# A change to a kernel

A Trainium2 kernel in raw Bass. Each change is traced through the code before it is run; then its result is given, and at the end why.

## The inputs

From the reference program:

~~~python
D_MODEL = 1024
BATCH = 1
SEQ = 512
DEPTH = 1
DEC_BATCH = 1
DEC_SEQ = 1024
PAST_LEN = 128
D_RNN = 1280
N_LRU_BLOCKS = 8
LRU_BLOCK = D_RNN // N_LRU_BLOCKS
LRU_C = 8.0
LRU_CONV_W = 4
LRU_CONV_PAD = (2, 1)
HEAD_DIM = 128
N_HEADS = D_MODEL // HEAD_DIM
N_KV_HEADS = 2
GROUP = N_HEADS // N_KV_HEADS
WINDOW = 128
BLOCK = 128
N_BUCKETS = 32
MAX_DISTANCE = 128
Q_DIM = N_HEADS * HEAD_DIM
KV_DIM = N_KV_HEADS * HEAD_DIM
D_FF = 3 * D_MODEL
FFN_CONV_W = 3
FFN_CONV_PAD = (1, 1)
ALPHA = (2.0 * DEPTH) ** 0.25
BETA = (8.0 * DEPTH) ** -0.25
LN_EPS = 1e-5
NEG_INF = -1e30
SPLIT_SIZES = (D_RNN, D_RNN, Q_DIM, KV_DIM, KV_DIM, D_MODEL, D_MODEL)
SPLIT_IDX = tuple(sum(SPLIT_SIZES[:i + 1]) for i in range(len(SPLIT_SIZES) - 1))
D_IN = sum(SPLIT_SIZES)
V_OFF = 2 * D_RNN + Q_DIM + KV_DIM
kernel_name = "hybrid_rglru_swa_encoder"
~~~

The reference program's inputs, by name, type and shape:

~~~text
x_prompt: float32 [1, 512, 1024]
x_sample: float32 [1, 1024, 1024]
rel_table: float32 [32, 8]
w_in: float32 [1, 1024, 6144]
b_in: float32 [1, 6144]
w_lru_conv: float32 [1, 4, 1280]
b_lru_conv: float32 [1, 1280]
w_rg_a: float32 [1, 2, 8, 160, 160]
b_rg_a: float32 [1, 2, 8, 160]
w_rg_x: float32 [1, 2, 8, 160, 160]
b_rg_x: float32 [1, 2, 8, 160]
lru_lambda: float32 [1, 2, 1280]
w_lru_out: float32 [1, 1280, 1024]
attn_sink: float32 [1, 8]
w_attn_out: float32 [1, 1024, 1024]
w_o: float32 [1, 1024, 1024]
b_o: float32 [1, 1024]
ln1_g: float32 [1, 1024]
ln1_b: float32 [1, 1024]
w_up: float32 [1, 1024, 6144]
b_up: float32 [1, 6144]
w_ffn_conv: float32 [1, 3, 6144]
b_ffn_conv: float32 [1, 6144]
w_down: float32 [1, 3072, 1024]
b_down: float32 [1, 1024]
ln2_g: float32 [1, 1024]
ln2_b: float32 [1, 1024]
~~~

## The kernel

This version passes the check below. Parts that the changes do not touch are left out, as marked.

~~~python
import math
from contextlib import ExitStack, contextmanager
import numpy as np
import concourse.bass as bass
from concourse import mybir
F32 = mybir.dt.float32
F32R = mybir.dt.float32r
ALU = mybir.AluOpType
ACT = mybir.ActivationFunctionType
P = 128
D_MODEL = 1024
KD = D_MODEL // P
# ... lines 13 to 34 left out
SEQS = (1024, 512)
NAMES = ("x_sample", "x_prompt")
TMAX = max(SEQS)
# ... lines 38 to 82 left out
for _q in range(len(SEQS)):
# ... lines 84 to 89 left out
    USE.append(_use)
    TOTAL.append(_count)
def use(q, phase, n, g=0):
    return USE[q][phase, n] + (SLOT.count(SLOT[n]) * g if phase == "mlp" else 0)
def build(nc, A, out):
    ctx = ExitStack()
    with ctx:
        base = 16512
        spot = [base]
        def place(name, shape, dtype=F32, at=None):
            size = int(np.prod(shape[1:])) * 4
            if at is None:
                at = spot[0]
                spot[0] = at + (size + 127) // 128 * 128
                assert spot[0] <= 229344, (name, spot[0])
            return nc.alloc_sbuf_tensor_at(name, shape, dtype, offset=at)
        def part(start):
            spot[0] = start
# ... lines 108 to 113 left out
        at_gs = spot[0]
        gs_raw = place("gs_raw", [96, GATEW])
        gs = place("gs", [96, GATEW], F32R)
        at_x = spot[0]
        wide = [place(f"X{n}", [P, KD, TMAX], F32R) for n in "HL"]
        turn = spot[0]
        decay_p = small[:, 0:2 * RT]
        decay_n = small[:, 2 * RT:4 * RT]
        q_bias = small[:, 4 * RT:4 * RT + HEADS]
        sm = 4 * RT + HEADS
        lam_t = [small[:, 160 + 2 * RT * i:160 + 2 * RT * (i + 1)] for i in range(4)]
        part(at_x)
        narrow = [place(f"X{n}1", [P, KD, SEQS[1]], F32R) for n in "HL"]
        x_in1 = place("x_in1", [P, KD, SEQS[1]])
        part(at_x + 32 * 1024)
        narrow_yr = [place(f"YR{n}1", [P, RT - BLOCKS, SEQS[1]], F32R) for n in "HL"]
        part(at_x + 44 * 1024)
        lanes = [place(f"W{i}", [P, 2, SLAB], F32R) for i in (5, 6)]
        part(turn + 64 * 1024)
        x_in = [place("x_in", [P, KD, TMAX]), x_in1]
        X = [wide, narrow]
        part(turn)
        u_raw = place("u_raw", [P, TMAX + 4])
        u = [place(f"u{i}", [P, TMAX]) for i in range(2)]
        u_head = place("u_head", [P, TMAX], F32R)
        u_tail = place("u_tail", [P, TMAX], F32R)
        u_stack = place("u_stack", [96, TMAX], F32R)
        at_sig = spot[0]
        sig = [place(f"sig{i}", [P, TMAX]) for i in range(4)]
        tau = [[place(f"tau{n}{i}", [P, TMAX]) for i in range(2)] for n in range(2)]
        sq = place("sq", [P, TMAX])
        gelu_g = place("gelu_g", [P, TMAX])
        sig_rest = place("sig_rest", [P, TMAX])
        ur = place("ur", [P, TMAX])
        ur_head = place("ur_head", [P, TMAX], F32R)
        ur_tail = place("ur_tail", [P, TMAX], F32R)
        gelu_gr = place("gelu_gr", [P, TMAX])
        sigr = [place(f"sigr{i}", [P, TMAX]) for i in range(4)]
        part(at_sig)
        onehot = place("onehot", [33, RELW])
        rel_tab = place("rel_tab", [33, HEADS * P])
        rel_row = place("rel_row", [P, HEADS, RELW])
        part(turn)
        QH = place("QH", [P, GROUP, TMAX], F32R)
        QL = place("QL", [P, GROUP, TMAX], F32R)
        KH = place("KH", [P, TMAX], F32R)
        KL = place("KL", [P, TMAX], F32R)
        VH = place("VH", [P, TMAX // P, P], F32R)
        VL = place("VL", [P, TMAX // P, P], F32R)
        qkv = [place(f"qkv{i}", [P, TMAX]) for i in range(2)]
        bias = place("bias", [P, GROUP, BAND])
        probs = [place(f"probs{i}", [P, GROUP, BAND]) for i in range(2)]
        PTH = place("PTH", [P, 3, CH], F32R)
        PTL = place("PTL", [P, 3, CH], F32R)
        AOH = [place(f"AOH{i}", [P, CH], F32R) for i in range(2)]
        AOL = [place(f"AOL{i}", [P, CH], F32R) for i in range(2)]
        mix_out = [place(f"mix_out{i}", [P, TMAX]) for i in range(2)]
        part(turn)
        AT = [[place(f"AT{n}", [P, KD, TMAX], F32R) for n in "HL"]]
        YR = [[place(f"YR{n}", [P, RT - BLOCKS, TMAX], F32R) for n in "HL"], narrow_yr]
        gate_in = [[place(f"gate_in{i}", [P, TMAX]) for i in range(2)]]
        z_out = [[place(f"z_out{i}", [P, TMAX]) for i in range(2)]]
        z_in = [[place(f"z_in{i}", [P, TMAX]) for i in range(2)]]
# ... lines 177 to 185 stand in the diff
        HH = place("HH", [P, FG, TMAX], F32R)
        HL = place("HL", [P, FG, TMAX], F32R)
        at_v = spot[0]
        v_raw = place("v_raw", [P, TMAX + 2])
        g_raw = place("g_raw", [P, TMAX + 2])
        v_conv = place("v_conv", [P, TMAX])
        g_conv = place("g_conv", [P, TMAX])
        squares = g_conv
        eps = small[:, 112:113]
        for i in range(2, 5):
            W.append(place(f"W{i}", [P, 2, D_MODEL], F32R))
        W += lanes
        part(at_v)
        g2 = place("g2", [P, D_MODEL])
        part(at_v + 2 * TMAX * 4)
        b2 = place("b2", [P, D_MODEL])
        part(at_h + 3 * TMAX * 4)
        g1_row = place("g1_row", [P, D_MODEL])
        part(at_h + (FG + 2) * TMAX * 4)
        down_row = place("down_row", [P, D_MODEL])
        b1_row = place("b1_row", [P, D_MODEL])
        for k in range(6):
            part(turn + 64 * 1024 + k * 8192 if k < 2 else at_h + (k - 2) * 8192)
            wo[0].append(place(f"wo{k}", [P, 2, D_MODEL], F32R))
        slabs = [W + z for z in wo]
        def half(q, slot, t):
            return slabs[q][slot][:, t, :]
        bo_row = acc[:, TMAX // P - 1, :]
        part(at_w)
        x_tok = [place(f"x_tok{i}", [P, SLAB])[:, 0:D_MODEL] for i in range(4)]
        part(at_gs)
        x1 = [place(f"x1{i}", [P, CH]) for i in range(2)]
        ps = ctx.enter_context(nc.psum_tensor("ps", [P, 8, CH], F32))
        def scratch(name, shape, dtype=F32):
            return nc.dram_tensor(name, shape, dtype).ap()
        w_split = scratch("w_split", (SLABS_SEQ, P, 2, SLAB))
        gs_dram = scratch("gs_dram", (BLOCKS, 96, GATEW))
        rel_dram = nc.dram_tensor("rel_dram", (HEADS, P, RELW), F32).ap()
        gate_dram = [scratch(f"gate_dram{q}", (16, P, T)) for q, T in enumerate(SEQS)]
        yh_dram = [scratch(f"yh_dram{q}", (RT, P, T)) for q, T in enumerate(SEQS)]
# ... lines 226 to 232 stand in the diff
            every = []
            def __init__(self, name):
                self.sem = sem(name)
                PerSeq.every.append(self.sem)
            def __getitem__(self, q):
                return self.sem
        def of_each(name):
            return [sem(f"{name}_{q}") for q in range(len(SEQS))]
        raw_in = [sem(f"raw_in{i}") for i in range(2)]
        stack_in = sem("stack_in")
        split_begun = sem("split_begun")
        w_saved = [sem(f"w_saved{i}") for i in range(5)]
        wo_saved = sem("wo_saved")
        gs_saved = sem("gs_saved")
        w_landed = [sem(f"w_landed{i}") for i in range(13)]
        split_done = sem("split_done")
        pool_step = sem("pool_step")
        slab_done = sem("slab_done")
        consts_in = sem("consts_in")
        consts_ready = sem("consts_ready")
        rel_mm = sem("rel_mm")
        rel_evac = sem("rel_evac")
        rel_stored = sem("rel_stored")
        exp_lam = sem("exp_lam")
        dve_step = sem("dve_step")
        act_step = sem("act_step")
        phase_end = sem("phase_end")
        x_landed = [sem(f"x_landed{i}") for i in range(KD // 2)]
        x_head_done = sem("x_head_done")
        x_split = sem("x_split")
        cleared = sem("cleared")
        pads_clear = of_each("pads_clear")
        proj_evac = of_each("proj_evac")
        gate_full = of_each("gate_full")
        gate_evac = of_each("gate_evac")
        raw_read = of_each("raw_read")
        u_split = of_each("u_split")
        stack_moved = of_each("stack_moved")
        rest_moved = of_each("rest_moved")
        conv_begun = of_each("conv_begun")
        input_gated = of_each("input_gated")
        decay_done = of_each("decay_done")
        q_ready = of_each("q_ready")
        root_done = of_each("root_done")
        scan_done = of_each("scan_done")
        y_ready = of_each("y_ready")
        y_stored = of_each("y_stored")
        mix_taken = PerSeq("mix_taken")
        mix_stored = [PerSeq(f"mix_stored{i}") for i in range(2)]
        qkv_evac = PerSeq("qkv_evac")
        qkv_split = PerSeq("qkv_split")
        bias_in = PerSeq("bias_in")
        v_turned = PerSeq("v_turned")
        v_split = PerSeq("v_split")
        scores_full = PerSeq("scores_full")
        scores_out = PerSeq("scores_out")
        shift_ready = PerSeq("shift_ready")
        exp_done = PerSeq("exp_done")
        probs_ready = PerSeq("probs_ready")
# ... lines 292 to 302 left out
        z_stored = [PerSeq(f"z_stored{i}") for i in range(2)]
        z_loaded = [PerSeq(f"z_loaded{i}") for i in range(2)]
        prod_taken = PerSeq("prod_taken")
# ... lines 306 to 350 left out
        def end_phase(eng, number, wait=True):
# ... lines 352 to 375 left out
        slab_at = {e: i for i, e in enumerate(order_lru)}
        proj_at = {e: i for i, e in enumerate([e for e in order_lru if e[0] != "gates"])}
        channel_at = {e[1:]: i for i, e in enumerate([e for e in order_lru if e[0] == "u"])}
        def feature_tile(h, jj):
            return BLOCKS + h if jj == REST_TILE else HALF * h + jj
        def behind_gates(h, jj):
            at = slab_at[("gates", h, jj)] + 1
            out = []
            while at < len(order_lru) and order_lru[at][0] != "gates":
                out.append(order_lru[at])
# ... lines 386 to 388 left out
        def out_before(q):
            return sum(T // P // 2 for T in SEQS[:q])
# ... lines 391 to 396 left out
        def stack_rests(eng, q, T, h, jj):
            eng.wait_ge(u_split[q], channel_at[(h, REST_TILE)] + 1)
            rows = slice(REST * jj, REST * (jj + 1))
            for n, src in enumerate((ur_head, ur_tail, ur_head)):
# ... lines 401 to 415 left out
        with nc.Block() as block:
            @block.sync
            def _(sp):
# ... lines 419 to 435 left out
                T = SEQS[0]
                width_of = [GATEW if e[0] == "gates" else D_MODEL for e in order_lru]
                for n, (kind, h, jj) in enumerate(order_lru):
# ... lines 439 to 483 left out
                T = SEQS[1]
                mlp_end = first_slab(0, "mlp") + 12 * (NG - 1) + 3
                last_gates = None
                for n, (kind, h, jj) in enumerate(order_lru):
# ... lines 488 to 526 left out
            def _(pool):
                order = Order(pool, pool_step)
                pool.sem_inc(split_done, 2)
                def split(s, slot, landed, width, saves):
# ... lines 531 to 535 left out
                    order(pool.tensor_scalar(half(0, slot, 0)[:, 0:width], raw[slot][:, 0:width], 1.0, 1.0, ALU.mult, ALU.mult))
                    return pool.tensor_tensor(half(0, slot, 1)[:, 0:width], raw[slot][:, 0:width],
                                              half(0, slot, 0)[:, 0:width].bitcast(F32), ALU.subtract)
                def split_stack(landed):
# ... lines 540 to 543 left out
                    order(pool.tensor_scalar(gs[:, :], gs_raw[:, :], 1.0, 1.0, ALU.mult, ALU.mult))
# ... lines 545 to 547 left out
                if True:
                    q, T = 0, SEQS[0]
                    s0 = first_slab(q, "lru")
                    gate = 0
                    for n, (kind, h, jj) in enumerate(order_lru):
# ... lines 553 to 568 left out
                    for k in range(KD):
# ... lines 570 to 577 left out
                        order(pool.tensor_scalar(head, raw[k % 2][:, 0:D_MODEL], 1.0, 1.0, ALU.mult, ALU.mult))
# ... lines 579 to 581 left out
                    def split_mlp(s, n, landed, free, saves):
# ... lines 583 to 588 left out
                        order(pool.tensor_scalar(half(0, slot, 0)[:, 0:D_MODEL], raw[n % 2][:, 0:D_MODEL], 1.0, 1.0, ALU.mult, ALU.mult))
# ... lines 590 to 606 left out
                q, T = 1, SEQS[1]
# ... lines 608 to 617 left out
            def _(pe):
# ... lines 619 to 621 left out
                def product(group, T, nk, lhs, rhs, ready=None):
                    last = None
                    for k in range(nk):
                        if ready:
                            ready(k)
                        for n, (wl, xl) in enumerate(((0, 0), (0, 1), (1, 0))):
# ... lines 628 to 643 left out
                for q, T in enumerate(SEQS):
# ... lines 645 to 655 left out
                    def gates(h, jj):
# ... lines 657 to 663 left out
                        for m in range(5):
# ... lines 665 to 668 left out
                            for i, (wl, xl) in enumerate(((0, 0), (0, 1), (1, 0))):
# ... lines 670 to 696 left out
                    for kv in range(KV):
# ... lines 698 to 725 left out
                        def scores(n, heads):
                            lo, hi = max(0, n - 1), min(nb, n + 2)
                            blk = kv * nb + n
                            for hd in heads:
# ... lines 730 to 734 left out
                                for i, (a, b) in enumerate(((QH, KH), (QH, KL), (QL, KH))):
# ... lines 736 to 738 left out
                        def mixture_gates(n, side):
# ... lines 740 to 747 left out
                            for k in range(KD):
                                for i, (wl, xl) in enumerate(((0, 0), (0, 1), (1, 0))):
# ... lines 750 to 770 left out
                        def mix_values(n):
# ... lines 772 to 776 left out
                            for i in range(hi - lo):
                                pe.wait_ge(pt_split[q], before + i + 1)
                                for j, (a, b) in enumerate(((VH, PTH), (VH, PTL), (VL, PTH))):
# ... lines 780 to 796 left out
                    for m in range(KD):
                        pe.wait_ge(prod_taken[q], m + 1)
# ... lines 799 to 803 left out
                    for m in range(KD):
                        pe.wait_ge(prod_taken[q], KD + m + 1)
# ... lines 806 to 811 left out
                    def mixed_out(tt, k):
                        pair = pair_of(tt)
                        for n, (wl, xl) in enumerate(((0, 0), (0, 1), (1, 0))):
# ... lines 815 to 827 left out
                    for k in range(KD):
                        slab_in(q, "w_o", k)
                        pe.wait_ge(mix_split[q], k + 3)
                        for tt in range(nt // 2):
                            if k == 0 and tt >= 2:
                                pe.wait_ge(prod_taken[q], 2 * KD + tt - 1)
# ... lines 834 to 836 left out
                    for tt in range(nt // 2, nt):
                        if tt >= 4:
                            pe.wait_ge(res_taken[q], tt - 3)
                        else:
                            pe.wait_ge(prod_taken[q], 2 * KD + tt - 1)
# ... lines 842 to 859 left out
                    def up_half(n, side):
# ... lines 861 to 864 left out
                        for k in range(KD):
# ... lines 866 to 870 left out
                            for i, (wl, xl) in enumerate(((0, 0), (0, 1), (1, 0))):
# ... lines 872 to 875 left out
                    def down_part(g, tt, kk):
# ... lines 877 to 879 left out
                        for n, (wl, xl) in enumerate(((0, 0), (0, 1), (1, 0))):
# ... lines 881 to 925 left out
                    if q + 1 < len(SEQS):
                        q += 1
                        for n in range(AHEAD):
                            pe.wait_ge(down_added[q - 1], nt * NG + n)
                            project(n, SEQS[q], "lru", n,
# ... lines 931 to 934 left out
            def _(act):
                order = Order(act, act_step)
                A1 = nc.scalar.activation
                def psum(group, T):
                    return ps[:, 2 * group:2 * group + T // CH, :].rearrange("p a b -> p (a b)")
# ... lines 940 to 942 left out
                def load_x(q):
                    for i in range(KD // 2):
                        act.dma_start(x_in[q][:, 2 * i:2 * i + 2, 0:SEQS[q]],
                                      A[f"xT{q}"][2 * i:2 * i + 2, :, :].rearrange("k p t -> p k t")).then_inc(x_landed[i], 16)
                def head_of_x(q, k):
                    act.wait_ge(x_landed[k // 2], 16 * (q + 1))
                    A1(X[q][0][:, k, 0:SEQS[q]], x_in[q][:, k, 0:SEQS[q]], ACT.Copy).then_inc(x_head_done, 1)
# ... lines 950 to 953 left out
                for q, T in enumerate(SEQS):
# ... lines 955 to 969 left out
                    def take_projection(e, dst, func, b):
                        n = proj_at[e]
                        act.wait_ge(slab_done, s0 + slab_at[e] + 3)
                        A1(dst, psum(n % 2, T), func, bias=b).then_inc(proj_evac[q], 1)
# ... lines 974 to 1073 left out
                    for kv in range(KV):
# ... lines 1075 to 1078 left out
                        for n in range(6):
# ... lines 1080 to 1086 left out
                            src = psum(QKV_GROUP[kv][n], T)
# ... lines 1088 to 1093 left out
                        mix_gate(LEAD_AT[kv], s0 + KV_AT[kv] + 6, psum(2, T))
# ... lines 1095 to 1104 left out
                            A1(stat[:, 12:16], stat[:, 16:20], ACT.Exp).then_inc(exp_done[q], 1)
                        def fills(n):
                            return [MIX_AT[kv] + f for f in range(n * per_block, min(FILLS[kv], (n + 1) * per_block))]
                        def heads_of(n):
                            lo, hi = max(0, n - 1), min(nb, n + 2)
                            blk = kv * nb + n
                            before = kv * pt_before(nb, nb) + pt_before(n, nb)
                            if blk:
                                act.wait_ge(attn_full[q], blk)
                            for i in range(hi - lo):
                                act.wait_ge(probs_turned[q], before + i + 1)
                                A1(PTH[:, i, :], ps[:, 4 + i, :], ACT.Copy).then_inc(pt_head[q], 1)
                            for m in fills(n):
                                half = (m - MIX_AT[kv]) % per_block
                                mix_gate(m, s0 + FILL_AT[kv] + m - MIX_AT[kv],
                                         psum(1, T) if per_block == 1 else ps[:, 2 + half, :])
                            act.wait_ge(attn_full[q], blk + 1)
                            if blk >= 2:
                                act.wait_ge(ao_stored[blk % 2][q], 32 * (blk // 2))
                            A1(AOH[blk % 2][:, :], ps[:, 7, :], ACT.Copy).then_inc(ao_head[q], 1)
                        def store(n):
                            blk = kv * nb + n
                            act.wait_ge(ao_split[q], blk + 1)
                            for dst, src in ((ah_dram[q], AOH), (al_dram[q], AOL)):
                                act.dma_start(dst[GROUP * kv:GROUP * (kv + 1), :, n * P:(n + 1) * P].rearrange("h p t -> p h t"),
                                              src[blk % 2][:, :].bitcast(F32).rearrange("p (h t) -> p h t", h=GROUP)).then_inc(ao_stored[blk % 2][q], 16)
                        exps(0)
                        for n in range(nb):
                            if n + 1 < nb:
                                exps(n + 1)
                            heads_of(n)
                            for m in fills(n):
                                store_mix_gate(m)
                            if n:
                                store(n - 1)
                            if kv == KV - 1 and fills(n) and not fills(n + 1):
                                for i in range(BLOCKS // 2):
                                    for dst, src in zip(X[q], (yh_dram, yl_dram)):
                                        for k in (2 * i, 2 * i + 1):
                                            act.dma_start(dst[:, k, 0:T].bitcast(F32), src[q][k, :, :]).then_inc(y_in[i][q], 16)
                        store(nb - 1)
                    for k in range(2):
                        act.wait_ge(ao_stored[k][q], 32 * nb)
                        act.wait_ge(mix_stored[k][q], 16 * 8)
                    act.wait_ge(act_step, order.count)
                    end_phase(act, end_of(q, "attn"))
                    for dst, src in zip(YR[q], (yh_dram, yl_dram)):
                        act.dma_start(dst[:, :, 0:T].bitcast(F32), src[q][BLOCKS:RT, :, :].rearrange("k p t -> p k t")).then_inc(y_in[4][q], 16)
                    def load_gate(i):
                        act.dma_start(gate_in[q][i % 2][:, 0:T], gate_dram[q][i, :, :]).then_inc(gate_loaded[i % 2][q], 16)
                    load_gate(0)
                    load_gate(1)
                    def load_attention(i):
                        for dst, src in zip(AT[q], (ah_dram, al_dram)):
                            act.dma_start(dst[:, 2 * i:2 * i + 2, 0:T].bitcast(F32),
                                          src[q][2 * i:2 * i + 2, :, :].rearrange("k p t -> p k t")).then_inc(at_in[q], 16)
                    def sigmoid(i):
                        act.wait_ge(gate_loaded[i % 2][q], 16 * (i // 2 + 1))
                        A1(gate_in[q][i % 2][:, 0:T], gate_in[q][i % 2][:, 0:T], ACT.Sigmoid).then_inc(gate_ready[q], 1)
                    sigmoid(0)
# ... lines 1165 to 1171 stand in the diff
                    for m in range(KD):
# ... lines 1173 to 1180 stand in the diff
                    nt = T // P
                    TH = T // 2
                    def load_x_tok(tt):
                        act.dma_start(x_tok[tt % 4], A[f"x{q}"][tt * P:(tt + 1) * P, :]).then_inc(x_tok_in[tt % 4][q], 16)
                    for tt in range(4):
                        if tt % 2 == 0:
                            act.wait_ge(slab_done, s0 + 1 + tt // 2)
                            if q == 0:
                                act.wait_ge(w_saved[tt // 2], 16 * use(q, "y_attn", KD - 2 + tt // 2))
                        load_x_tok(tt)
                    act.dma_start(bo_row, A["b_o"].partition_broadcast(P)).then_inc(bo_in[q], 16)
                    def normalise_token_tile(tt):
                        stat = ln_stat(tt % 4)
                        act.wait_ge(norm_ready[q], tt + 1)
                        A1(acc[:, tt, :], acc[:, tt, :], ACT.Identity, scale=stat[:, 3:4],
                           bias=stat[:, 4:5]).then_inc(normed[q], 1)
                    def take_back(half):
                        for k in range(KD):
                            g = half * KD + k
                            act.wait_ge(back[q], g + 1)
                            if g >= 2:
                                act.wait_ge(x1_split[q], g - 1)
                            A1(x1[g % 2][:, 0:TH], ps[:, 4 + 2 * half + k % 2, 0:TH], ACT.Identity, scale=col("ln1_g", k),
                               bias=col("ln1_b", k)).then_inc(x1_made[q], 1)
                    for tt in range(nt):
                        if tt == nt - 1:
                            take_back(0)
                        act.wait_ge(var_ready[q], tt + 1)
                        if tt + 4 < nt:
                            load_x_tok(tt + 4)
                        A1(ln_stat(tt % 4)[:, 2:3], ln_stat(tt % 4)[:, 1:2], ACT.Sqrt).then_inc(std_ready[q], 1)
                        normalise_token_tile(tt)
                    if q == 0:
                        act.wait_ge(wo_saved, 16 * 6)
                    for dst, name in ((g1_row, "ln1_g"), (b1_row, "ln1_b"), (down_row, "b_down")):
                        act.dma_start(dst[:, :], A[name].partition_broadcast(P)).then_inc(rows_in[q], 16)
                    take_back(1)
                    s0 = first_slab(q, "mlp")
                    act.wait_ge(pads_clear[q], 6)
                    with act.Fori(0, NG) as g:
                        for n in range(FG):
                            for k, dst in enumerate((v_raw, g_raw)):
                                act.wait_ge(slab_done, s0 + 12 * g + 2 * n + k + 3)
                                act.wait_ge(conv_done[q], 2 * FG * g + 2 * n + k + 1)
                                A1(dst[:, 1:T + 1], psum(k, T), ACT.Identity,
                                   bias=col("b_up", FT * k + FG * g + n)).then_inc(up_evac[q], 1)
                            act.wait_ge(conv_done[q], 2 * FG * g + 2 * n + 4)
                            A1(g_conv[:, 0:T], g_conv[:, 0:T], ACT.Gelu_apprx_tanh).then_inc(gelu_done[q], 1)
                    act.dma_start(g2[:, :], A["ln2_g"].partition_broadcast(P)).then_inc(affine_in[q], 16)
                    if q + 1 < len(SEQS):
                        load_x(q + 1)
                    act.wait_ge(h_split[q], FG * NG)
                    act.dma_start(b2[:, :], A["ln2_b"].partition_broadcast(P)).then_inc(affine_in[q], 16)
                    if q + 1 < len(SEQS):
                        for k in range(KD):
                            head_of_x(q + 1, k)
                    def store_out(tt):
                        act.wait_ge(out_ready[q], tt + 1)
                        act.dma_start(out[q][tt * P:(tt + 1) * P, :], raw[tt % 2][:, 0:D_MODEL]).then_inc(out_stored[tt % 2], 16)
# ... lines 1240 to 1247 left out
                    if q + 1 == len(SEQS):
# ... lines 1249 to 1255 left out
            def _(dve):
                order = Order(dve, dve_step)
                V = nc.vector
                def psum(group, T):
                    return ps[:, 2 * group:2 * group + T // CH, :].rearrange("p a b -> p (a b)")
                def tell(ins, s, value):
                    ins.then_inc(s, 1)
                    dve.wait_ge(s, value)
                def log_sigmoid_of_lambda():
                    lam = cols[:, COLS["lam"]:COLS["lam"] + 2 * RT]
                    t0, e, s, s2 = lam_t
                    order(V.tensor_scalar(t0, lam, -1.0, None, ALU.mult))
                    tell(V.tensor_tensor(t0, t0, lam, ALU.max), consts_ready, 1)
                    dve.wait_ge(exp_lam, 1)
                    order(V.tensor_scalar(s, e, 2.0, None, ALU.add))
                    order(V.reciprocal(s, s))
                    order(V.tensor_tensor(s, s, e, ALU.mult))
                    order(V.tensor_tensor(s2, s, s, ALU.mult))
                    terms = 9
                    order(V.tensor_scalar(t0, s2, 1.0 / (2 * terms + 1), None, ALU.mult))
                    for k in range(terms - 1, 0, -1):
                        order(V.scalar_tensor_tensor(out=t0, in0=t0, scalar=1.0 / (2 * k + 1), in1=s2, op0=ALU.add, op1=ALU.mult))
                    order(V.scalar_tensor_tensor(out=t0, in0=t0, scalar=1.0, in1=s, op0=ALU.add, op1=ALU.mult))
                    order(V.tensor_scalar(t0, t0, -2.0, None, ALU.mult))
                    order(V.scalar_tensor_tensor(out=t0, in0=lam, scalar=0.0, in1=t0, op0=ALU.min, op1=ALU.add))
                    order(V.tensor_scalar(decay_p, t0, 8.0, None, ALU.mult))
                    order(V.tensor_scalar(decay_n, t0, -8.0, None, ALU.mult))
                def tail_of_x(q, k):
                    dve.wait_ge(x_head_done, KD * q + k + 1)
                    tell(V.tensor_tensor(X[q][1][:, k, 0:SEQS[q]], x_in[q][:, k, 0:SEQS[q]], X[q][0][:, k, 0:SEQS[q]].bitcast(F32),
                                         ALU.subtract), x_split, KD * q + k + 1)
                for q, T in enumerate(SEQS):
                    for s, n in ((scan_done, 2), (y_ready, 1)):
                        dve.sem_inc(s[q], n)
                    if q == 0:
# ... lines 1291 to 1293 left out
                        order(V.tensor_scalar(q_bias, cols[:, COLS["b_qkv"]:COLS["b_qkv"] + HEADS], SCALE, None, ALU.mult))
# ... lines 1295 to 1297 left out
                    tell(V.memset(u_raw[:, 0:2], 0.0), pads_clear[q], 1)
                    tell(V.memset(u_raw[:, T + 2:T + 4], 0.0), pads_clear[q], 2)
                    def convolve(h, jj):
# ... lines 1301 to 1303 left out
                        for k in range(1, 4):
                            ins = V.scalar_tensor_tensor(out=dst[:, 0:T], in0=u_raw[:, k:k + T], scalar=col("conv_w", RT * k + tile),
                                                         in1=dst[:, 0:T], op0=ALU.mult, op1=ALU.add)
                            if k < 3:
                                order(ins)
                            else:
                                tell(ins, raw_read[q], number + 1)
                    def split_channels(h, jj):
                        src, head, tail = (ur, ur_head, ur_tail) if jj == REST_TILE else (u[jj % 2], u_head, u_tail)
                        order(V.tensor_copy(head[:, 0:T], src[:, 0:T]))
                        tell(V.tensor_tensor(tail[:, 0:T], src[:, 0:T], head[:, 0:T].bitcast(F32), ALU.subtract),
                             u_split[q], channel_at[(h, jj)] + 1)
                    def decay_steps(h, jj, r, i, chan):
                        n = 5 * h + jj
                        order(V.tensor_tensor(i[0], i[0], chan[:, 0:T], ALU.mult))
                        tell(V.tensor_tensor(i[1], i[1], chan[:, 0:T], ALU.mult), input_gated[q], n + 1)
                        for d in range(2):
                            dve.wait_ge(decay_done[q], 6 * n + 5 + d)
                            tau_d = tau[n % 2][d][:, 0:T]
                            tell(V.scalar_tensor_tensor(out=tau_d, in0=square(d, T), scalar=1.0, in1=tau_d, op0=ALU.add, op1=ALU.mult),
                                 q_ready[q], 2 * n + d + 1)
                    def recur(h, jj, r, i, gate):
                        n = 5 * h + jj
                        tau_j = [t[:, 0:T] for t in tau[n % 2]]
                        for d in range(2):
                            dve.wait_ge(root_done[q], 2 * n + d + 1)
                            order(V.tensor_tensor(i[d], i[d], tau_j[d], ALU.mult))
                            o, a, b = (z if d == 0 else z[:, ::-1] for z in (tau_j[d], r[d], i[d]))
                            tell(V.tensor_tensor_scan(o, a, b, 0.0, ALU.mult, ALU.add), scan_done[q], 2 * n + d + 3)
                        order(V.tensor_tensor(tau_j[0], tau_j[0], tau_j[1], ALU.add))
                        dve.wait_ge(proj_evac[q], proj_at[("g", h, jj)] + 3)
                        order(V.tensor_tensor(tau_j[0], tau_j[0], gate, ALU.mult))
                        dve.wait_ge(y_stored[q], 32 * (n + 1))
                        order(V.tensor_copy(tau_j[1].bitcast(F32R), tau_j[0]))
                        tell(V.tensor_tensor(tau_j[0].bitcast(F32R), tau_j[0], tau_j[1], ALU.subtract),
# ... lines 1339 to 1369 left out
                    for s, n in ((prod_taken, 2), (mix_split, 2), (conv_done, 2), (down_added, 1)):
                        dve.sem_inc(s[q], n)
                    nb = T // P
                    for kv in range(KV):
                        def split_values():
# ... lines 1375 to 1378 left out
                            tell(V.tensor_tensor(vl, vps, vh.bitcast(F32), ALU.subtract), v_split[q], kv + 1)
                        if kv == 0:
                            split_values()
                        for n in range(1, 6):
# ... lines 1383 to 1388 left out
                            tell(V.tensor_tensor(tl, qkv[g % 2][:, 0:T], hd.bitcast(F32), ALU.subtract),
                                 qkv_split[q], 5 * kv + n)
                            if kv and n == 1:
                                split_values()
                        dve.wait_ge(bias_in[q], 16 * (kv + 1))
                        def shift(n):
                            lo, hi = max(0, n - 1), min(nb, n + 2)
                            blk = kv * nb + n
                            w = (hi - lo) * P
                            off = P * (lo - (n - 1))
                            stat = small[:, sm + 24 * (blk % 2):sm + 24 * (blk % 2) + 24]
                            sink = cols[:, COLS["sink"] + GROUP * kv:COLS["sink"] + GROUP * (kv + 1)]
                            if blk >= 2:
                                dve.wait_ge(probs_turned[q], pt_count(blk - 1, nb))
                            for hd in range(GROUP):
                                dve.wait_ge(scores_full[q], GROUP * blk + hd + 1)
                                tell(V.tensor_tensor_reduce(out=probs[blk % 2][:, hd, 0:w], in0=ps[:, hd % 2, 0:w],
                                                            in1=bias[:, hd, off:off + w], scale=1.0, scalar=NEG,
                                                            op0=ALU.add, op1=ALU.max, accum_out=stat[:, hd:hd + 1]),
                                     scores_out[q], GROUP * blk + hd + 1)
                            order(V.tensor_tensor(stat[:, 0:4], stat[:, 0:4], sink, ALU.max))
                            order(V.tensor_tensor(stat[:, 16:20], sink, stat[:, 0:4], ALU.subtract))
                            tell(V.tensor_scalar(stat[:, 4:8], stat[:, 0:4], -1.0, None, ALU.mult), shift_ready[q], blk + 1)
                        def normalise(n):
                            lo, hi = max(0, n - 1), min(nb, n + 2)
                            blk = kv * nb + n
                            w = (hi - lo) * P
                            stat = small[:, sm + 24 * (blk % 2):sm + 24 * (blk % 2) + 24]
                            dve.wait_ge(exp_done[q], blk + 1)
                            order(V.tensor_tensor(stat[:, 8:12], stat[:, 8:12], stat[:, 12:16], ALU.add))
                            order(V.reciprocal(stat[:, 20:24], stat[:, 8:12]))
                            for hd in range(GROUP):
                                ins = V.tensor_scalar(probs[blk % 2][:, hd, 0:w], probs[blk % 2][:, hd, 0:w],
                                                      stat[:, 20 + hd:21 + hd], None, ALU.mult)
                                if hd < GROUP - 1:
                                    order(ins)
                                else:
                                    tell(ins, probs_ready[q], blk + 1)
                        def tails_of(n):
                            lo, hi = max(0, n - 1), min(nb, n + 2)
                            blk = kv * nb + n
                            before = kv * pt_before(nb, nb) + pt_before(n, nb)
                            for i in range(hi - lo):
                                dve.wait_ge(pt_head[q], before + i + 1)
                                tell(V.tensor_tensor(PTL[:, i, :], ps[:, 4 + i, :], PTH[:, i, :].bitcast(F32), ALU.subtract),
                                     pt_split[q], before + i + 1)
                            dve.wait_ge(ao_head[q], blk + 1)
                            if blk >= 2:
                                dve.wait_ge(ao_stored[blk % 2][q], 32 * (blk // 2))
                            tell(V.tensor_tensor(AOL[blk % 2][:, :], ps[:, 7, :], AOH[blk % 2][:, :].bitcast(F32), ALU.subtract),
                                 ao_split[q], blk + 1)
                        shift(0)
                        for n in range(nb):
                            normalise(n)
                            if n + 1 < nb:
                                shift(n + 1)
                            tails_of(n)
                    end_phase(dve, end_of(q, "attn"))
                    s0 = first_slab(q, "y_lru")
# ... lines 1448 to 1456 stand in the diff
                        mixed = gate_in[q][m % 2][:, 0:T]
# ... lines 1458 to 1465 stand in the diff
                    def statistics(src, stat, stats6, announce, value):
                        for half in range(2):
                            order(V.bn_stats(stats6[:, 6 * half:6 * half + 6], src[:, CH * half:CH * (half + 1)]))
                        order(V.bn_aggr(stat[:, 0:2], stats6))
                        tell(V.tensor_scalar(stat[:, 1:2], stat[:, 1:2], EPS, None, ALU.add), announce, value)
                    def scale_and_shift(stat, announce, value):
                        order(V.reciprocal(stat[:, 3:4], stat[:, 2:3]))
                        tell(V.scalar_tensor_tensor(out=stat[:, 4:5], in0=stat[:, 0:1], scalar=-1.0, in1=stat[:, 3:4],
                                                    op0=ALU.mult, op1=ALU.mult), announce, value)
                    stats6 = small[:, sm + 48:sm + 60]
                    s0 = first_slab(q, "w_o")
                    nt = T // P
                    TH = T // 2
                    def prepare(tt):
                        dve.wait_ge(x_tok_in[tt % 4][q], 16 * (tt // 4 + 1))
                        order(V.scalar_tensor_tensor(out=x_tok[tt % 4], in0=x_tok[tt % 4], scalar=ALPHA, in1=bo_row,
                                                     op0=ALU.mult, op1=ALU.add))
                    def add_residual(tt):
                        if tt < nt - 1:
                            dve.wait_ge(mixed_full[q], tt + 1)
                        else:
                            dve.wait_ge(slab_done, s0 + KD + 2)
                        pair = (tt + 2) % 4
                        tell(V.tensor_tensor(acc[:, tt, :], x_tok[tt % 4],
                                             ps[:, 2 * pair:2 * pair + 2, :].rearrange("p a b -> p (a b)"), ALU.add),
                             res_taken[q], tt + 1)
                        if tt >= 4:
                            dve.wait_ge(normed[q], tt - 3)
                        statistics(acc[:, tt, :], ln_stat(tt % 4), stats6, var_ready[q], tt + 1)
                        dve.wait_ge(std_ready[q], tt + 1)
                        scale_and_shift(ln_stat(tt % 4), norm_ready[q], tt + 1)
                    def split_back(half):
                        at = slice(half * TH, (half + 1) * TH)
                        for k in range(KD):
                            g = half * KD + k
                            dve.wait_ge(x1_made[q], g + 1)
                            order(V.tensor_copy(X[q][0][:, k, at], x1[g % 2][:, 0:TH]))
                            tell(V.tensor_tensor(X[q][1][:, k, at], x1[g % 2][:, 0:TH], X[q][0][:, k, at].bitcast(F32), ALU.subtract),
                                 x1_split[q], g + 1)
                    dve.wait_ge(bo_in[q], 16)
                    for tt in range(4):
                        prepare(tt)
                    for tt in range(nt):
                        if tt >= nt // 2 and tt + 2 < nt and nt > 4:
                            for t in (2 * (tt - nt // 2) + 4, 2 * (tt - nt // 2) + 5):
                                prepare(t)
                        if tt == nt - 1:
                            split_back(0)
                        add_residual(tt)
                    split_back(1)
                    s0 = first_slab(q, "mlp")
                    n_clear = 2
                    if q == 0:
                        dve.wait_ge(wo_saved, 16 * 6)
                    for buf in (v_raw, g_raw):
                        for at in (0, T + 1):
                            n_clear += 1
                            tell(V.memset(buf[:, at:at + 1], 0.0), pads_clear[q], n_clear)
                    def pair(g, n):
                        for k, (src, dst) in enumerate(((v_raw, v_conv), (g_raw, g_conv))):
                            tile = FT * k + FG * g + n
                            dve.wait_ge(up_evac[q], 2 * FG * g + 2 * n + k + 3)
                            order(V.tensor_scalar(dst[:, 0:T], src[:, 0:T], col("fconv_w", tile), col("fconv_b", tile),
                                                  ALU.mult, ALU.add))
                            order(V.scalar_tensor_tensor(out=dst[:, 0:T], in0=src[:, 1:T + 1], scalar=col("fconv_w", 2 * FT + tile),
                                                         in1=dst[:, 0:T], op0=ALU.mult, op1=ALU.add))
                            tell(V.scalar_tensor_tensor(out=dst[:, 0:T], in0=src[:, 2:T + 2], scalar=col("fconv_w", 4 * FT + tile),
                                                        in1=dst[:, 0:T], op0=ALU.mult, op1=ALU.add),
                                 conv_done[q], 2 * FG * g + 2 * n + k + 3)
                        dve.wait_ge(gelu_done[q], FG * g + n + 1)
                        order(V.tensor_tensor(v_conv[:, 0:T], v_conv[:, 0:T], g_conv[:, 0:T], ALU.mult))
# ... lines 1537 to 1539 left out
                        tell(V.tensor_tensor(HL[:, n, 0:T], v_conv[:, 0:T], HH[:, n, 0:T].bitcast(F32), ALU.subtract),
# ... lines 1541 to 1546 left out
                    def add_down(g, tt):
                        bank = 2 * ((tt + 2) % 4)
                        wait_down(g, tt)
                        tell(V.tensor_tensor(acc[:, tt, :], ps[:, bank:bank + 2, :].rearrange("p a b -> p (a b)"), acc[:, tt, :], ALU.add),
                             down_added[q], nt * g + tt + 2)
                    def start_sum(tt):
                        order(V.scalar_tensor_tensor(out=acc[:, tt, :], in0=acc[:, tt, :], scalar=ALPHA, in1=g1_row[:, :],
                                                     op0=ALU.mult, op1=ALU.mult))
                        order(V.tensor_tensor(acc[:, tt, :], acc[:, tt, :], down_row[:, :], ALU.add))
                    pair(0, 0)
                    dve.wait_ge(rows_in[q], 48)
                    order(V.scalar_tensor_tensor(out=down_row[:, :], in0=b1_row[:, :], scalar=ALPHA, in1=down_row[:, :],
                                                 op0=ALU.mult, op1=ALU.add))
# ... lines 1560 to 1576 left out
                    for tt in range(nt):
# ... lines 1578 to 1581 left out
                        tell(V.tensor_tensor_reduce(out=acc[:, tt, :], in0=ps[:, bank:bank + 2, :].rearrange("p a b -> p (a b)"),
                                                    in1=acc[:, tt, :], scale=1.0, scalar=0.0, op0=ALU.add, op1=ALU.add,
                                                    accum_out=stat[:, 0:1]), down_added[q], nt * (NG - 1) + tt + 2)
                        tell(V.tensor_scalar(stat[:, 1:2], stat[:, 0:1], -1.0 / D_MODEL, None, ALU.mult), mean2[q], tt + 1)
                        dve.wait_ge(out_stored[tt % 2], 16 * (out_before(q) + tt // 2))
                        order(V.scalar_tensor_tensor(out=row, in0=acc[:, tt, :], scalar=stat[:, 1:2], in1=g2[:, :], op0=ALU.add, op1=ALU.mult))
                        dve.wait_ge(std2[q], tt + 1)
                        order(V.reciprocal(stat[:, 3:4], stat[:, 2:3]))
                        tell(V.scalar_tensor_tensor(out=row, in0=row, scalar=stat[:, 3:4], in1=b2[:, :], op0=ALU.mult, op1=ALU.add),
# ... lines 1591 to 1606 left out
def kernel(**inputs):
# ... lines 1608 to 1660 left out
    for q, name in enumerate(NAMES):
# ... lines 1662 to 1666 left out
    outs = [nc.dram_tensor(f"y{q}", (T, D_MODEL), F32, kind="ExternalOutput").ap() for q, T in enumerate(SEQS)]
    build(nc, aps, outs)
    r = run_bass_kernel_spmd(nc, [arrays], core_ids=[0])
    y = {name: r.results[0][f"y{q}"].reshape(1, T, D_MODEL) for q, (name, T) in enumerate(zip(NAMES, SEQS))}
    return y["x_prompt"], y["x_sample"]
~~~

## The check

Each version is built for the chip and then run in the instruction-level simulator with its race detector on. The run must end, and the outputs must be finite and agree with the reference within bounds. A version can fail by a data race, a semaphore race, a deadlock, NaN or inf, wrong values, a read of memory that it has not written, or a refusal by the build. The simulator fills memory that was never written with NaN and refuses most reads of bytes that still belong to an earlier tile. The race detector takes semaphore waits and drains, with what follows from them, as order. Queue order serves between TensorE's matmuls and transposes, except in the row-tile case below; on another engine it does not order a compute instruction's write after an earlier compute instruction's read, whatever the distance. It also counts as data races, when nothing orders them, two engines on one PSUM bank and 32-partition quadrant, reads included; two matmuls from different row tiles of one tiling mode into one bank and quadrant; and two Pool instructions in which different Q7 cores both read or both write the same 16 partitions, the cores being counted from each operand's start partition. A wait on an engine's compute instruction covers its earlier compute instructions. Most reads of SBUF or PSUM bytes last written under another tensor's name are refused, padding included.

## Change 1, to the kernel above

~~~diff
--- before.py
+++ after.py
@@ -177,9 +177,12 @@
         part(turn)
         AT.append([place(f"AT{n}1", [P, KD, SEQS[1]], F32R) for n in "HL"])
         gate_in.append([place(f"gate_in{i}1", [P, SEQS[1]]) for i in range(2)])
-        z_out.append([place(f"z_out{i}1", [P, SEQS[1]]) for i in range(2)])
-        z_in.append([place(f"z_in{i}1", [P, SEQS[1]]) for i in range(2)])
+        z_kept = [place(f"z_kept{m}", [P, SEQS[1]]) for m in range(4)]
         wo = [[], [place(f"wo{k}1", [P, 2, D_MODEL], F32R) for k in range(6)]]
+        part(at_gs)
+        z_kept += [place(f"z_kept{m}", [P, SEQS[1]]) for m in (4, 5)]
+        part(at_x + 40 * 1024)
+        z_kept += [place(f"z_kept{m}", [P, SEQS[1]]) for m in (6, 7)]
         part(turn)
         acc = place("acc", [P, TMAX // P, D_MODEL])
         at_h = spot[0]
@@ -226,7 +229,7 @@
         yl_dram = [scratch(f"yl_dram{q}", (RT, P, T)) for q, T in enumerate(SEQS)]
         ah_dram = [scratch(f"ah_dram{q}", (HEADS, P, T)) for q, T in enumerate(SEQS)]
         al_dram = [scratch(f"al_dram{q}", (HEADS, P, T)) for q, T in enumerate(SEQS)]
-        z_dram = [scratch(f"z_dram{q}", (KD, P, T)) for q, T in enumerate(SEQS)]
+        z_dram = scratch("z_dram", (KD, P, SEQS[0]))
         def sem(name):
             return ctx.enter_context(nc.semaphore(name))
         class PerSeq:
@@ -1165,7 +1168,8 @@
                     for m in range(KD):
                         sigmoid(m + 1)
                         act.wait_ge(prod_taken[q], m + 3)
-                        act.dma_start(z_dram[q][m, :, :], z_out[q][m % 2][:, 0:T]).then_inc(z_stored[m % 2][q], 16)
+                        if q == 0:
+                            act.dma_start(z_dram[m, :, :], z_out[q][m % 2][:, 0:T]).then_inc(z_stored[m % 2][q], 16)
                         load_gate(m + 2)
                         if m < KD // 2:
                             load_attention(m)
@@ -1173,8 +1177,9 @@
                         if m >= 2:
                             act.wait_ge(mix_split[q], m - 2 + 3)
                             load_gate(KD + m)
-                        act.wait_ge(z_stored[m % 2][q], 16 * (m // 2 + 1))
-                        act.dma_start(z_in[q][m % 2][:, 0:T], z_dram[q][m, :, :]).then_inc(z_loaded[m % 2][q], 16)
+                        if q == 0:
+                            act.wait_ge(z_stored[m % 2][q], 16 * (m // 2 + 1))
+                            act.dma_start(z_in[q][m % 2][:, 0:T], z_dram[m, :, :]).then_inc(z_loaded[m % 2][q], 16)
                         if m:
                             sigmoid(KD + m)
                     s0 = first_slab(q, "w_o")
@@ -1448,9 +1453,10 @@
                     for m in range(KD):
                         dve.wait_ge(slab_done, s0 + m + 3)
                         dve.wait_ge(gate_ready[q], m + 1)
-                        if m >= 2:
+                        if q == 0 and m >= 2:
                             dve.wait_ge(z_stored[m % 2][q], 16 * (m // 2))
-                        tell(V.tensor_tensor(z_out[q][m % 2][:, 0:T], psum(m % 2, T), gate_in[q][m % 2][:, 0:T], ALU.mult),
+                        gated = z_kept[m] if q else z_out[q][m % 2]
+                        tell(V.tensor_tensor(gated[:, 0:T], psum(m % 2, T), gate_in[q][m % 2][:, 0:T], ALU.mult),
                              prod_taken[q], m + 3)
                     s0 = first_slab(q, "y_attn")
                     for m in range(KD):
@@ -1458,8 +1464,12 @@
                         dve.wait_ge(slab_done, s0 + m + 3)
                         dve.wait_ge(gate_ready[q], KD + m + 1)
                         tell(V.tensor_tensor(mixed, psum(m % 2, T), mixed, ALU.mult), prod_taken[q], KD + m + 3)
-                        dve.wait_ge(z_loaded[m % 2][q], 16 * (m // 2 + 1))
-                        order(V.tensor_tensor(mixed, mixed, z_in[q][m % 2][:, 0:T], ALU.add))
+                        if q == 0:
+                            dve.wait_ge(z_loaded[m % 2][q], 16 * (m // 2 + 1))
+                        else:
+                            dve.wait_ge(prod_taken[q], KD + m + 3)
+                        gated = z_kept[m] if q else z_in[q][m % 2]
+                        order(V.tensor_tensor(mixed, mixed, gated[:, 0:T], ALU.add))
                         order(V.tensor_copy(X[q][0][:, m, 0:T], mixed))
                         tell(V.tensor_tensor(X[q][1][:, m, 0:T], mixed, X[q][0][:, m, 0:T].bitcast(F32), ALU.subtract),
                              mix_split[q], m + 3)
~~~

### Trace

1. The diff, hunk by hunk.
 - Hunk 1: `z_out` and `z_in` lose their q=1 entries. `z_kept[0..3]` take their place after `gate_in{i}1`, `z_kept[4,5]` go to `at_gs`, and `z_kept[6,7]` to `at_x + 40 * 1024`.
 - Hunk 2: `z_dram` becomes one DRAM tensor (8, P, 1024) instead of a list.
 - Hunk 3 (ACT, y_lru loop): the store to `z_dram`, with its `z_stored` increment, runs only for q=0.
 - Hunk 4 (ACT, y_attn loop): the `z_stored` wait and the load with its `z_loaded` increment run only for q=0.
 - Hunk 5 (DVE, y_lru): the `z_stored` wait is q=0 only; the product goes to `z_kept[m]` for q=1.
 - Hunk 6 (DVE, y_attn): for q=1 the `z_loaded` wait becomes `prod_taken[q] >= KD+m+3`, and the addend is `z_kept[m]`.

2. First four buffers. From `turn`, AT1 takes 2 x 8 x 512 x 4 = 32 KiB and `gate_in` takes 4 KiB, so `z_kept0..3` lie at +36 to +44 KiB. The old four tiles of 2 KiB filled the same 8 KiB, so `wo{k}1` still begins at +44 KiB. No growth there. Does anything overwrite +36..44 KiB before y_attn ends? `acc` covers 0..32 KiB. `HH` starts at +32 KiB, but it is written in the mlp phase, after `split_back(1)` and `pair(0, 0)`. The attention tensors at `turn` are finished before `end_phase(dve, end_of(q, "attn"))`, which precedes the first write; its body is left out, but ACT drains its stores before its own call, and the replaced tiles held these bytes at this point too.

3. The pair at `at_gs`. `z_kept4,5` use 4096 bytes. Does that run into `at_x`? The definition of GATEW is left out. The printed `x1` tiles are also placed at `at_gs`, 2 x 512 x 4 = 4096 bytes, and for q=1 `split_back(0)` reads `x1[g % 2][:, 0:TH]` while it writes `X[q][0][:, k, at]`. TH is 256 there, so this shows only the first 1 KiB of each in use at q=1; for q=0 TH is 512 and all 4096 bytes of `x1` are live while X, also starting at `at_x`, is written. An overlap would corrupt q=0 in the passing version, so 4 KiB fits before `at_x`. The lane arithmetic in step 4 agrees.

4. The pair at `at_x + 40 KiB`. Narrow XH and XL take 0..32 KiB. `narrow_yr` starts at 32 KiB and holds two tensors of (RT − BLOCKS) = 10 − 8 = 2 tiles, 4 KiB each, ending at 40 KiB. `lanes` start at 44 KiB. `z_kept6,7` are 2 x 2 KiB, 40..44 KiB: an exact fit. With SLAB 1280, each lane is 10240 bytes and two end at 64 KiB, which is `turn`; 640-wide gate slabs would also make `gs_raw` and `gs` together 5120 bytes, consistent with step 3. What else owns 40..44 KiB? `x_in1` spans 32..48 KiB, so its k=4,5 lie there. They are read for q=1 by `head_of_x` and by GpSimd's `tensor_tensor` to make X, before q=1's projections and so before attention. Wide X belongs to q=0. No printed line refills `x_in1` after q=1 starts, since `load_x(q + 1)` is guarded by `q + 1 < len(SEQS)`.

5. Old users of `at_gs` for q=1: `gs` is consumed by PE gate products in the lru phase. Could a gate matmul still be reading when DVE writes `z_kept5`? DVE first does `dve.wait_ge(slab_done, s0 + m + 3)` with s0 of y_lru, an increment reached only after PE's earlier slabs, the gates included. The Trainium skill's TensorE page states that matmuls start and complete in program order. So the write is behind every gate read.
 The next user is `x1`. ACT writes it in `take_back(0)` after `back[q]`, which needs token tiles built from w_o; PE's `pe.wait_ge(mix_split[q], k + 3)` for k=0..7 puts those behind all DVE additions. Closed.

6. Indices, written before read. For q=1, y_lru m=0..7 writes `z_kept[m][:, 0:512]`, and y_attn m=0..7 reads the same name and range. The list has 4+2+2 = 8 entries in order 0..7. Each byte read was last written under its own name. `tensor_tensor` has one PSUM operand in the product and none in the add; all SBUF operands begin at partition 0, so two SBUF inputs start in the same quadrant, as the Vector page asks.

7. The DVE read after write. The write goes through `tell(..., prod_taken[q], m + 3)`, which does `ins.then_inc(s, 1)` then `dve.wait_ge(s, value)`. `prod_taken` starts at 2: m=0 reaches 3, m=4 reaches 7, m=7 reaches 10. In y_attn, m=0 gives 8+3 = 11 and m=7 gives 18. The added `dve.wait_ge(prod_taken[q], KD + m + 3)` asks for 11 and 18, exactly what the preceding `tell` has already seen. It cannot block, and the add of `mixed` is ordered after the product as well.

8. Waits that left with the DMA, q=1. The DVE wait `z_stored >= 16*(m//2)` protected reuse of two `z_out` slots; eight separate buffers have no reuse. ACT's `z_stored` wait protected the DRAM read, now absent. The DVE `z_loaded` wait covered the load, also absent. Did these also order `gate_in`? In y_lru, `load_gate(m + 2)` still follows `act.wait_ge(prod_taken[q], m + 3)`, after DVE's read of slot m%2. In y_attn, m=2 waits `mix_split >= 3`, so m=0's in-place use of slot 0 is over before gate 10 loads; m=7 waits 8, covering m=5. `sigmoid` waits `gate_loaded`. Nothing borrowed an order from the removed waits.

9. Semaphore counts. `z_stored` and `z_loaded` are `PerSeq`, one semaphore for both sequences, so q=1 previously needed a reset, whose lines are left out. Can missing q=1 increments starve a wait? All printed waits on either are now inside `q == 0` (or `q == 0 and m >= 2`). For q=0, m=7 still gives 4 stores per parity, 64, and the waits reach 16*(7//2+1) = 64. A reset after q=0 follows the same waits as before, and no later increment meets it.

10. Python names and DRAM. `z_out[q]` and `z_in[q]` are evaluated only when q is 0, thanks to the conditional expressions and the `if`. `z_dram[m, :, :]` is [128, 1024], matching `[:, 0:T]` with T=1024. Tensor names `z_kept0..7` are distinct. ACT's `load_attention(m)` and the y_attn PSUM banks are untouched; X at y_attn m=0 is still written only after slab s0+3, behind PE's y_lru reads.

11. `x_tok` against `z_kept4,5`: x_tok loads can begin while y_attn m=7 finishes. `x1` occupies the same 4 KiB, and at q=0, tt=nt−1, `split_back(0)` consumes full-width `x1` before `add_residual(tt)` reads `x_tok[3]`; later tiles likewise coexist with it. The last two token slots must be clear of `at_gs`, and tiles 0 and 1 lie lower from `at_w`. No overlap.

12. Weighing. No fault was found. The riskiest access is DVE's write of `z_kept5..7` onto former `gs` and `x_in1` bytes; `dve.wait_ge(slab_done, s0 + m + 3)` puts it behind PE's lru work, and the 40..44 KiB gap is exact. The remaining doubt is in unprinted reset and phase lines. The forecast is a pass.

Verdict before the run: it passes the check (chance of passing: 91 in 100).

### Result

The version passed the check. It also gave the right result on a Trainium2 chip.

## Why change 1 passed

A near version failed with a data race:

~~~text
RaceCondition: Single-core race (core 0)
READ(wo51_142) without proper synchronization with prior op WRITE(W4_152) that updates w_landed4 to 16, but this READ only waited on w_landed4 >= 0. The prior op is SDMA packets on HWDGE queue of SP (qSPDynamicHW) engines 0,1,2,3,4,5,6,7,8,9,10,11,12,13,14,15 (#508 on engine 0).
Prior Instruction I-1073 :  SP DMACopy wait:S[slab_done]>=227 out=[dt.float32@W4_152_set:[[2048, 128], [1024, 2], [1, 1024]]] in=[dt.float32@w_split_set+26214400:[[1280, 256], [1, 1], [1, 1024]]] queue=qSPDynamicHW mode=Copy oob_is_err=True cce_op=AluOpType.bypass single_packet=False ant_dge_precooked=False  update:S[w_landed4]+=16
[cut]
~~~

From that version to this one:

~~~diff
--- before.py
+++ after.py
@@ -178,6 +178,10 @@
         AT.append([place(f"AT{n}1", [P, KD, SEQS[1]], F32R) for n in "HL"])
         gate_in.append([place(f"gate_in{i}1", [P, SEQS[1]]) for i in range(2)])
-        z_kept = [place(f"z_kept{m}", [P, SEQS[1]]) for m in range(KD)]
+        z_kept = [place(f"z_kept{m}", [P, SEQS[1]]) for m in range(4)]
         wo = [[], [place(f"wo{k}1", [P, 2, D_MODEL], F32R) for k in range(6)]]
+        part(at_gs)
+        z_kept += [place(f"z_kept{m}", [P, SEQS[1]]) for m in (4, 5)]
+        part(at_x + 40 * 1024)
+        z_kept += [place(f"z_kept{m}", [P, SEQS[1]]) for m in (6, 7)]
         part(turn)
         acc = place("acc", [P, TMAX // P, D_MODEL])
~~~

The easiest place to break was the address of `wo{k}1`, which is placed directly after `z_kept` at `turn`. From the code, AT1 takes 32 KiB and `gate_in` 4 KiB. Four `z_kept` tiles take 8 KiB, as the two `z_out` and two `z_in` tiles did, so `wo01` still begins at +44 KiB and `wo51` covers +84 to +92.

In the near version `range(KD)` put all eight tiles, 16 KiB, there. `wo51` then covers +92 to +100. With FG = 4, inferred from twelve slabs per group, `W4` begins 32 + 32 + 16.25 = +80.25 KiB for `W2`, plus 16, at +96.25. The two overlap by 3.75 KiB. The message names this pair: READ of `wo51` against an SP DMA WRITE of `W4`, with the read having waited only for `w_landed4 >= 0`. From the message, the rule is that a DMA write and another engine's access to the same bytes need synchronization, by semaphore waits and drains or what follows from them. By the message the read had not waited for the load of `W4`; the line with its own wait is left out.

`range(4)` together with the two `part(...)` lines restores the address. `z_kept4,5` use the `x1` space, and `z_kept6,7` fill +40 to +44 KiB of `at_x` between `narrow_yr` and `lanes`. `wo51` still overlaps `W2` and `W3`; the lines that order those are left out.

The trace in hindsight. The forecast was right. Step 2 decided it: 8 KiB replaced 8 KiB, "so `wo{k}1` still begins at +44 KiB". It did not compare `wo51` with `W4`, the pair a shift makes race, and step 12 ranked other accesses as riskiest.

Step 11 is false in "later tiles likewise coexist with it": for q=0, nt is 8 and `split_back(0)` comes at tt=7, the last tile, so only `x_tok[3]` is read afterwards. Its claim about the last two slots and `at_w` was a guess. Step 2 is loose in placing the writes of `HH` after `pair(0, 0)`: `pair` makes `HL[:, n, 0:T]` from `HH[:, n, 0:T]`, so `pair(0, 0)` already needs `HH[:, 0]`; the bytes at +36 to +44 KiB are `HH[:, 1]` and `HH[:, 2]`, which come with later pairs. Step 4 took SLAB as 1280 from an unprinted definition; the near message's 1280 row step is consistent with it. Step 9 leaned on an unprinted reset. The pass finds no fault in the reset or in the placements at `at_gs` and `at_x`.

To carry over. When tiles in a hand-placed region change in number, recompute the address of every tile placed after them and compare it with buffers of other names that a DMA may be filling then, since a wait on one slot's semaphore need not cover another slot's bytes.
